# Rescheduling of the GLA gate preparation, the order of Vector work in differential attention, and the spread of expert slots

A Trainium2 kernel in raw Bass, reviewed for correctness before it was run.

## The reference

~~~python
import math
import jax
import jax.numpy as jnp
from jax import lax
import numpy as np
D_MODEL = 1024
BATCH = 1
SEQ = 1024
DEPTH = 1
DA_HEADS = 4
DA_HEAD_DIM = 64
DA_V_DIM = 2 * DA_HEAD_DIM
GLA_HEADS = 4
GLA_DK = 64
GLA_DV = 128
GLA_GATE_RANK = 16
GLA_TAU = 16.0
GLA_CHUNK = 64
MEM_LEN = 256
XA_HEADS = 4
XA_HEAD_DIM = 128
N_BRANCH = 3
PEER_HEADS = 8
PEER_N_KEYS = 128
PEER_N_EXPERTS = PEER_N_KEYS * PEER_N_KEYS
PEER_QDIM = 256
PEER_TOPK = 16
PEER_TOKEN_BLOCK = 128
Q_BLOCK = 128
RMS_EPS = 1e-6
D_IN_PROJ = (3 * DA_HEADS * 2 * DA_HEAD_DIM + 2 * GLA_HEADS * GLA_DK + 2 * GLA_HEADS * GLA_DV + GLA_GATE_RANK + XA_HEADS * XA_HEAD_DIM + N_BRANCH * D_MODEL)
kernel_name = "hybrid_diffattn_gla_memxattn_peer"
def _in_proj_splits():
    sizes = [DA_HEADS * 2 * DA_HEAD_DIM, DA_HEADS * 2 * DA_HEAD_DIM, DA_HEADS * DA_V_DIM,
             GLA_HEADS * GLA_DK, GLA_HEADS * GLA_DK, GLA_HEADS * GLA_DV, GLA_HEADS * GLA_DV, GLA_GATE_RANK,
             XA_HEADS * XA_HEAD_DIM, N_BRANCH * D_MODEL]
    splits, acc = [], 0
    for s in sizes[:-1]:
        acc += s
        splits.append(acc)
    return splits
def _rmsnorm(t, w):
    tf = t.astype(jnp.float32)
    y = tf * lax.rsqrt(jnp.mean(tf * tf, axis=-1, keepdims=True) + RMS_EPS)
    return (y * w.astype(jnp.float32)).astype(t.dtype)
def _alibi_slopes(n_heads):
    return jnp.exp2(-8.0 * jnp.arange(1, n_heads + 1, dtype=jnp.float32) / n_heads)
def _diff_attention(q, k, v, lam, slopes):
    B, H, _, S, d = q.shape
    nblk = S // Q_BLOCK
    kpos = jnp.arange(S, dtype=jnp.int32)
    scale = d ** -0.5
    q_blocks = q.reshape(B, H, 2, nblk, Q_BLOCK, d).transpose(3, 0, 1, 2, 4, 5)
    def block(args):
        q_blk, i = args
        qpos = i * Q_BLOCK + jnp.arange(Q_BLOCK, dtype=jnp.int32)
        dist = qpos[:, None] - kpos[None, :]
        bias = -slopes[:, None, None] * dist.astype(jnp.float32)[None]
        s = jnp.einsum('bhmqd,bhmkd->bhmqk', q_blk, k).astype(jnp.float32) * scale + bias[None, :, None]
        s = jnp.where(dist[None, None, None] >= 0, s, -jnp.inf)
        p = jax.nn.softmax(s, axis=-1)
        w = p[:, :, 0] - lam * p[:, :, 1]
        return jnp.einsum('bhqk,bhkv->bhqv', w.astype(v.dtype), v)
    out = lax.map(block, (q_blocks, jnp.arange(nblk, dtype=jnp.int32)))
    return out.transpose(1, 2, 0, 3, 4).reshape(B, H, S, v.shape[-1])
def _gla(q, k, v, log_a):
    B, S, H, dk = q.shape
    dv = v.shape[-1]
    C = GLA_CHUNK
    n = S // C
    out_dtype = v.dtype
    def to_chunks(t):
        return t.astype(jnp.float32).reshape(B, n, C, H, t.shape[-1]).transpose(1, 0, 3, 2, 4)
    qc, kc, vc, gc = to_chunks(q * (dk ** -0.5)), to_chunks(k), to_chunks(v), to_chunks(log_a)
    causal = jnp.tril(jnp.ones((C, C), dtype=bool))
    def step(state, inp):
        qt, kt, vt, gt = inp
        b = jnp.cumsum(gt, axis=2)
        o_inter = jnp.einsum('bhcd,bhde->bhce', qt * jnp.exp(b), state)
        diff = b[:, :, :, None, :] - b[:, :, None, :, :]
        decay = jnp.exp(jnp.where(causal[:, :, None], diff, -jnp.inf))
        a = jnp.einsum('bhtd,bhsd,bhtsd->bhts', qt, kt, decay)
        o_intra = jnp.einsum('bhts,bhse->bhte', a, vt)
        b_last = b[:, :, -1:, :]
        k_dec = kt * jnp.exp(b_last - b)
        state = state * jnp.exp(b_last[:, :, 0, :])[..., None] + jnp.einsum('bhcd,bhce->bhde', k_dec, vt)
        return state, o_inter + o_intra
    state0 = jnp.zeros((B, H, dk, dv), jnp.float32)
    _, o = lax.scan(step, state0, (qc, kc, vc, gc))
    return o.transpose(1, 0, 3, 2, 4).reshape(B, S, H, dv).astype(out_dtype)
def _mem_attention(q, k, v):
    d = q.shape[-1]
    s = jnp.einsum('bshd,bmhd->bhsm', q, k).astype(jnp.float32) * (d ** -0.5)
    p = jax.nn.softmax(s, axis=-1)
    return jnp.einsum('bhsm,bmhd->bshd', p.astype(v.dtype), v)
def _peer(xn, w_q, sub_keys, expert_u, expert_v):
    B, S, D = xn.shape
    T = PEER_TOKEN_BLOCK
    K = PEER_TOPK
    H = PEER_HEADS
    x_blocks = xn.reshape(-1, T, D)
    def block(xb):
        q = (xb @ w_q).reshape(T, H, 2, PEER_QDIM // 2)
        s = jnp.einsum('thpc,pnc->thpn', q, sub_keys).astype(jnp.float32)
        top_s, top_i = lax.top_k(s, K)
        cand_s = top_s[:, :, 0, :, None] + top_s[:, :, 1, None, :]
        cand_i = top_i[:, :, 0, :, None] * PEER_N_KEYS + top_i[:, :, 1, None, :]
        best_s, best_j = lax.top_k(cand_s.reshape(T, H, K * K), K)
        idx = jnp.take_along_axis(cand_i.reshape(T, H, K * K), best_j, axis=-1)
        g = jax.nn.softmax(best_s, axis=-1)
        u = expert_u[idx]
        v = expert_v[idx]
        act = jax.nn.gelu(jnp.einsum('thkd,td->thk', u, xb).astype(jnp.float32), approximate=False)
        return jnp.einsum('thk,thkd->td', (g * act).astype(xb.dtype), v)
    return lax.map(block, x_blocks).reshape(B, S, D)
def setup_inputs(seed: int = 0) -> dict:
    key = jax.random.key(seed)
    ks = iter(jax.random.split(key, 32))
    L, D = DEPTH, D_MODEL
    f32 = jnp.float32
    def nrm(shape, scale):
        return jax.random.normal(next(ks), shape, f32) * scale
    def gain(shape):
        return 1.0 + 0.02 * jax.random.normal(next(ks), shape, f32)
    da_w = DA_HEADS * DA_V_DIM
    gla_w = GLA_HEADS * GLA_DV
    xa_w = XA_HEADS * XA_HEAD_DIM
    return {
        'x': nrm((BATCH, SEQ, D), 1.0),
        'mem': nrm((BATCH, MEM_LEN, D), 1.0),
        'mix_norm_w': gain((L, D)),
        'w_in': nrm((L, D, D_IN_PROJ), D ** -0.5),
        'da_q_norm_w': gain((L, DA_HEAD_DIM)),
        'da_k_norm_w': gain((L, DA_HEAD_DIM)),
        'da_lambda': nrm((L, 4, DA_HEAD_DIM), 0.1),
        'da_out_norm_w': gain((L, DA_V_DIM)),
        'gla_w_gate': nrm((L, GLA_GATE_RANK, GLA_HEADS * GLA_DK), GLA_GATE_RANK ** -0.5),
        'gla_b_gate': nrm((L, GLA_HEADS * GLA_DK), 0.01),
        'gla_out_norm_w': gain((L, GLA_DV)),
        'mem_norm_w': gain((L, D)),
        'w_mem_kv': nrm((L, D, 2 * xa_w), D ** -0.5),
        'xa_q_norm_w': gain((L, XA_HEAD_DIM)),
        'xa_k_norm_w': gain((L, XA_HEAD_DIM)),
        'w_br_da': nrm((L, da_w, D), da_w ** -0.5),
        'w_br_gla': nrm((L, gla_w, D), gla_w ** -0.5),
        'w_br_xa': nrm((L, xa_w, D), xa_w ** -0.5),
        'w_out': nrm((L, D, D), D ** -0.5),
        'ffn_norm_w': gain((L, D)),
        'peer_w_q': nrm((L, D, PEER_HEADS * PEER_QDIM), D ** -0.5),
        'peer_sub_keys': nrm((L, 2, PEER_N_KEYS, PEER_QDIM // 2), (PEER_QDIM // 2) ** -0.5),
        'peer_u': nrm((L, PEER_N_EXPERTS, D), D ** -0.5),
        'peer_v': nrm((L, PEER_N_EXPERTS, D), 0.1),
    }
def reference(x, mem, mix_norm_w, w_in, da_q_norm_w, da_k_norm_w, da_lambda, da_out_norm_w,
              gla_w_gate, gla_b_gate, gla_out_norm_w, mem_norm_w, w_mem_kv, xa_q_norm_w, xa_k_norm_w,
              w_br_da, w_br_gla, w_br_xa, w_out, ffn_norm_w, peer_w_q, peer_sub_keys, peer_u, peer_v):
    B, S, D = x.shape
    M = mem.shape[1]
    slopes = _alibi_slopes(DA_HEADS)
    splits = _in_proj_splits()
    for l in range(DEPTH):
        xn = _rmsnorm(x, mix_norm_w[l])
        proj = xn @ w_in[l]
        (da_q, da_k, da_v, gl_q, gl_k, gl_v, gl_r, gl_g, xa_q, gate_logits) = jnp.split(proj, splits, axis=-1)
        dq = _rmsnorm(da_q.reshape(B, S, DA_HEADS, 2, DA_HEAD_DIM), da_q_norm_w[l]).transpose(0, 2, 3, 1, 4)
        dk = _rmsnorm(da_k.reshape(B, S, DA_HEADS, 2, DA_HEAD_DIM), da_k_norm_w[l]).transpose(0, 2, 3, 1, 4)
        dv = da_v.reshape(B, S, DA_HEADS, DA_V_DIM).transpose(0, 2, 1, 3)
        lam_init = 0.8 - 0.6 * math.exp(-0.3 * l)
        lvec = da_lambda[l].astype(jnp.float32)
        lam = jnp.exp(jnp.sum(lvec[0] * lvec[1])) - jnp.exp(jnp.sum(lvec[2] * lvec[3])) + lam_init
        o_da = _diff_attention(dq, dk, dv, lam, slopes)
        o_da = (_rmsnorm(o_da, da_out_norm_w[l]) * (1.0 - lam_init)).transpose(0, 2, 1, 3).reshape(B, S, DA_HEADS * DA_V_DIM)
        log_a = jax.nn.log_sigmoid((gl_g @ gla_w_gate[l] + gla_b_gate[l]).astype(jnp.float32)) / GLA_TAU
        o_gla = _gla(gl_q.reshape(B, S, GLA_HEADS, GLA_DK), gl_k.reshape(B, S, GLA_HEADS, GLA_DK),
                     gl_v.reshape(B, S, GLA_HEADS, GLA_DV), log_a.reshape(B, S, GLA_HEADS, GLA_DK))
        o_gla = _rmsnorm(o_gla, gla_out_norm_w[l]).reshape(B, S, GLA_HEADS * GLA_DV) * jax.nn.silu(gl_r)
        mem_n = _rmsnorm(mem, mem_norm_w[l])
        mk, mv = jnp.split(mem_n @ w_mem_kv[l], 2, axis=-1)
        xq = _rmsnorm(xa_q.reshape(B, S, XA_HEADS, XA_HEAD_DIM), xa_q_norm_w[l])
        mk = _rmsnorm(mk.reshape(B, M, XA_HEADS, XA_HEAD_DIM), xa_k_norm_w[l])
        mv = mv.reshape(B, M, XA_HEADS, XA_HEAD_DIM)
        o_xa = _mem_attention(xq, mk, mv).reshape(B, S, XA_HEADS * XA_HEAD_DIM)
        g = jax.nn.sigmoid(gate_logits.astype(jnp.float32)).astype(x.dtype).reshape(B, S, N_BRANCH, D)
        merged = (g[:, :, 0] * (o_da @ w_br_da[l]) + g[:, :, 1] * (o_gla @ w_br_gla[l])
                  + g[:, :, 2] * (o_xa @ w_br_xa[l]))
        x = x + merged @ w_out[l]
        x = x + _peer(_rmsnorm(x, ffn_norm_w[l]), peer_w_q[l], peer_sub_keys[l], peer_u[l], peer_v[l])
    return x
_drawn_inputs = setup_inputs
def setup_inputs(seed=0):
    import zlib
    import numpy as np
    out = dict(_drawn_inputs(seed))
    spreads = {}
    factors = {'mix_norm_w': 3.014,
     'da_q_norm_w': 7.815,
     'da_k_norm_w': 6.785,
     'da_out_norm_w': 49.592,
     'gla_b_gate': 21.89,
     'gla_out_norm_w': 20.088,
     'mem_norm_w': 8.0,
     'xa_q_norm_w': 8.0,
     'xa_k_norm_w': 8.0,
     'ffn_norm_w': 58.279}
    for name, (base, spread) in spreads.items():
        noise = np.random.default_rng([zlib.crc32(name.encode()), seed]).standard_normal(out[name].shape)
        drawn = base * np.exp(spread * noise) if base else spread * noise
        out[name] = jnp.asarray(drawn.astype(out[name].dtype))
    for name, factor in factors.items():
        out[name] = (out[name] * factor).astype(out[name].dtype)
    return out
~~~

## The kernel before

This version passed the check below.

Parts that the change does not touch are left out, as marked.

~~~python
from contextlib import ExitStack
import numpy as np
import concourse.bass as bass
from concourse import mybir
F32 = mybir.dt.float32
U32 = mybir.dt.uint32
ALU = mybir.AluOpType
ACT = mybir.ActivationFunctionType
AX = mybir.AxisListType.X
P = 128
D = 1024
SEQ = 1024
KC = D // P
NT = 2
T = NT * P
STEPS = SEQ // T
EPS = 1e-6
DA_H, DA_D, DA_V = 4, 64, 128
GL_H, GL_K, GL_V, GL_R, GL_TAU = 4, 64, 128, 16, 16.0
CH = 64
SUB = 16
CLAMP = 60.0 * GL_TAU
XA_H, XA_D = 4, 128
HEADS, NKEY, TOPK = 8, 128, 16
LAM_INIT = 0.8 - 0.6 * 1.0
SLOPE = [2.0 ** (-8.0 * (h + 1) / DA_H) for h in range(DA_H)]
MASKED = -1.0e30
LOWEST = -3.0e38
WHOLE, SHORT = 4, 4
CAND = WHOLE * TOPK + (TOPK - WHOLE) * SHORT
C_DAQ, C_DAK, C_DAV = 0, 512, 1024
C_GQK, C_GV, C_GR, C_GG = 1536, 2048, 2560, 3072
C_XQ, C_GATE = 3088, 3600
HALF = 512
K_ID, K_TRI, K_RESET, K_IOTA, K_DIST, K_QS, K_END = 0, 128, 192, 448, 464, 1488, 1496
# ... lines 36 to 48 left out
RANKS = 6
def front(n):
    return [("K", n), ("V", n), ("KT", n, 0), ("KT", n, 1), ("Q", n), ("GQK", n), ("QT", n, 0), ("QT", n, 1)]
def places_of(n):
# ... lines 53 to 71 left out
    if n < STEPS:
        out += [("XT", n + 1, 0), ("XT", n + 1, 1)]
    out += [("WQ", n, 3), ("SC", n, 2), ("SC", n, 3)]
    ranks = [[("R", n, t, i) for i in range(RANKS)] for t in range(NT)]
    if n < STEPS:
# ... lines 77 to 79 left out
NBANK = 3
JOBS = [job for n in range(STEPS + 1) for job in places_of(n) if job[0] != "R"]
PLACE = {job: (i % NBANK, i // NBANK) for i, job in enumerate(JOBS)}
W_BLOCKS = []
# ... lines 84 to 87 left out
for _n in range(1, STEPS + 1):
    if _n == 1:
        for _job, _at in (("K", C_DAK), ("V", C_DAV), ("Q", C_DAQ), ("GQK", C_GQK)):
            need("in", _at, (_job, 1), "cols" if _job == "GQK" else "rows")
    for _job, _at in (("XQ", C_XQ), ("GV", C_GV), ("GR", C_GR)):
        need("in", _at, (_job, _n), "rows")
    for _hf in range(2):
        for _b in range(3):
            need("in", C_GATE + _b * D + _hf * HALF, ("GATE", _n, _hf, _b), "cols")
            need(f"br{_b}", _hf * HALF, ("BR", _n, _hf, _b), "all")
    for _nb in range(2):
        need("out", _nb * HALF, ("WO", _n, _nb), "rows")
    for _j in range(4):
        need("wq", _j * HALF, ("WQ", _n, _j), "cols")
    if _n < STEPS:
        for _job, _at in (("K", C_DAK), ("V", C_DAV), ("Q", C_DAQ), ("GQK", C_GQK)):
            need("in", _at, (_job, _n + 1), "cols" if _job == "GQK" else "rows")
W_SLOTS = 4
W_AT = {(job, part): i for i, (_, _, job, (_, part)) in enumerate(W_BLOCKS)}
W_FIRST = [job for _, _, job, part in W_BLOCKS if part in (("rows", 0), ("cols", 0))]
NORMS = [("MK", 0)] + [(what, n) for n in range(1, STEPS + 1) for what in ("K", "Q", "XQ", "DA", "GLA")]
RING, LAG, LEAD, PUT = 16, 4, 2, 12
DIAGS = 4
NB = HEADS * TOPK
def row_slots(n):
    return 8 if n == STEPS else 4
assert PUT <= RING - DIAGS and NB % RING == 0
SPAN = {"GQK": 14, "QT": 1, "GG": 2, "GL": 2, "XQ": 14, "XQT": 3, "XS": 3, "XPT": 3, "XO": 3, "S": 3, "WT": 1, "OV": 3, "GV": 30, "KD": 3,
        "AT": 5, "GO": 2, "SU": 2, "GR": 14, "OT": 5, "GATE": 15, "BR": 8, "WO": 14, "X2T": 4, "WQ": 15, "SC": 5, "XT": 2,
        "K": 14, "V": 14, "Q": 14, "KT": 1, "R": 5}
BEFORE, SINCE = {}, {}
def spread():
    places = [p for n in range(STEPS + 1) for p in places_of(n)]
    starts = [places.index(("R", m, 1, 0)) for m in range(1, STEPS + 1)]
    for p in places[:starts[0]]:
        BEFORE[p] = SINCE[p] = 0
    for m, (at, end) in enumerate(zip(starts, starts[1:] + [len(places)])):
        total = sum(SPAN[p[0]] for p in places[at:end])
        count = NT * NB if m + 1 < STEPS else RING
        so_far = 0
        for p in places[at:end]:
            SINCE[p] = NT * NB * m + count * so_far / total
            so_far += SPAN[p[0]]
            BEFORE[p] = NT * NB * m + count * so_far / total
spread()
class Picks:
    def __init__(self, slot):
        self.slot, self.done = slot, 0
    def upto(self, job, share=1.0):
        target = int(SINCE[job] + (BEFORE[job] - SINCE[job]) * share + 0.001)
        while self.done < target:
            self.slot(self.done)
            self.done += 1
def build(nc, a):
    with ExitStack() as ctx:
        def sb(name, shape, dt=F32):
            return ctx.enter_context(nc.sbuf_tensor(name, shape, dt))
        def sem(name):
            return ctx.enter_context(nc.semaphore(name))
        consts = sb("consts", [P, K_END])
        ident = consts[:, K_ID:K_TRI]
        tri = consts[:, K_TRI:K_RESET]
        reset = consts[:, K_RESET:K_IOTA]
        iota = consts[:, K_IOTA:K_DIST]
        dist = consts[:, K_DIST:K_QS]
# ... lines 153 to 171 left out
        V = sb("V", [P, SEQ // P, DA_H * DA_V])
        state = sb("state", [P, GL_H, GL_V])
        W = sb("W", [P, W_SLOTS, KC * HALF // 2])
# ... lines 175 to 192 left out
        AREA = 6144
# ... lines 194 to 198 left out
            return x.rearrange(f"p ({' '.join(names)}) -> p {' '.join(names)}", **{c: s for c, s in zip(names[1:], shape[1:])})
        def area(at, *shape):
            assert at + int(np.prod(shape)) <= AREA
            return parts(arena[:, at:at + int(np.prod(shape))], *shape)
        sq = area(AREA - 1024, 1024)
        wT = area(AREA - 1024, SEQ)
        w_rows = W[:, :, :].rearrange("p i n -> p (i n)").rearrange("p (r d) -> p r d", d=D)
        more = row_slots(STEPS) - row_slots(1)
        u_rows = [ub[:, i, :] for i in range(row_slots(1))] + [w_rows[:, i, :] for i in range(more)]
        v_rows = [vb[:, i, :] for i in range(row_slots(1))] + [w_rows[:, more + i, :] for i in range(more)]
        lam_in = area(2048, 4 * DA_D)
        sq_front = area(1024, 1024)
        kn = qn = area(2048, NT, 2 * DA_H, DA_D)
        gqk = area(0, 4, T)
        gb = area(1024, 2, T)
        xq = area(3584, NT, XA_H, XA_D)
        ggT = area(4608, T)[0:GL_R, :]
        xqT = area(1536, XA_H, T)
        px = area(2560, XA_H, T)
        pxT = area(3584, XA_H, 2, P)
        pw = area(1536, 2, SEQ)
        p1 = area(3584, SEQ)
        oda = parts(xs[:, 0, :], NT, DA_H, DA_V)
        ogl = parts(xs[:, 1, :], NT, GL_H, GL_V)
        gqi = area(1536, 2, T)
        gqt = area(2048, 2, T)
        gkt = area(2560, 2, 4, 256)
        gkd = area(4608, 2, T)
        kdT = area(0, NT, 2, P)
        at_s = area(512, NT, 2, GL_H, CH)
        gv = area(AREA - 1024, NT, GL_H * GL_V)
        gr = area(0, NT, GL_H * GL_V)
        oT = [area(4096, 4, T), area(5120, 4, T), oT_xa]
        merged = area(0, KC, T)
        sg = area(2048, 4, T)
        tmp = area(3072, 4, T)
        sc = area(0, NT, 4, NKEY)
        xn2T = area(1024, KC, T)
        qp = area(3072, 2, 4 * T)
        hot = area(0, HEADS // 2, TOPK, TOPK)
        cand = area(3072, HEADS, CAND)
        bv = area(3072 + HEADS * CAND, HEADS, TOPK)
        bj = area(4096, 4, HEADS, TOPK).bitcast(U32)
        tif = area(4608, 16, TOPK)
        bf = sb("bf", [P, 8, HEADS, TOPK])
        tv = area(5120, NT, 16, TOPK)
        ti = area(5632, NT, 16, TOPK).bitcast(U32)
        bank = [ctx.enter_context(nc.psum_tensor(f"bank{i}", [P, 1024], F32)) for i in range(NBANK)]
        acc = ctx.enter_context(nc.psum_tensor("acc", [P, D], F32))
# ... lines 248 to 265 left out
        sig_ready = sem("sig_ready")
        gla_ln = sem("gla_ln")
        gla_args = sem("gla_args")
        gla_exps = sem("gla_exps")
# ... lines 270 to 325 left out
        CONST_LOADS = [
# ... lines 327 to 335 left out
        N_CONST = 16 * len(CONST_LOADS)
# ... lines 337 to 343 left out
        def _(sp):
# ... lines 345 to 374 left out
            load_blocks(("MV", 0))
            sp.wait_ge(*filled(("XT", 0, 1)))
            load_x(1)
            load_blocks(("GQK", 1))
            for n in range(1, STEPS + 1):
                load_blocks(("GATE", n, 0, 0))
                sp.wait_ge(*filled(("OT", n, 1)))
                load_x(n)
                load_blocks(("WO", n, 1))
                sp.wait_ge(*evacuated(("WO", n, 1)))
                for t in range(NT):
                    sp.dma_start(y_tiles[NT * (n - 1) + t], xs[:, t, :]).then_inc(x1_out, 16)
# ... lines 387 to 396 left out
        def _(pool):
# ... lines 398 to 421 left out
            for n in range(1, STEPS + 1):
                first = NT * NB * (n - 1)
                if n == STEPS:
                    pool.wait_ge(*filled(("WQ", n, 3)))
                for i in range(LAG):
                    gather_u(n, first + i, i)
# ... lines 428 to 444 left out
        def _(pe):
# ... lines 446 to 484 left out
            def project_front(n):
                pe.wait_ge(*evacuated(("XT", n, 1)))
                token_major(("K", n), xnT)
                token_major(("V", n), xnT)
# ... lines 489 to 531 left out
            def diff_attention(n):
                us = units()
                def scores(u):
                    t, h = us[u]
                    cols = (NT * (n - 1) + t + 1) * P
                    for m in range(2):
                        picks.upto(("S", n, u, m))
                        ps, full = claim(pe, ("S", n, u, m))
                        if u == 0 and m == 0:
                            pe.wait_ge(*evacuated(("QT", n, 1)))
                            pe.wait_ge(*evacuated(("KT", n, 1)))
                        rows = slice(DA_D * m, DA_D * (m + 1))
                        for c in range(0, cols, HALF):
# ... lines 545 to 563 left out
            def gla(n):
# ... lines 565 to 579 left out
                for c in range(T // CH):
# ... lines 581 to 584 left out
                    if c == 0:
                        pe.wait_ge(*evacuated(("KD", n)))
                        pe.wait_ge(*evacuated(("GV", n)))
                        pe.wait_ge(*(evacuated(("SU", n - 1, T // CH - 1)) if n > 1 else (state_zero, 1)))
                    else:
                        pe.wait_ge(*evacuated(("SU", n, c - 1)))
                    pe.wait_ge(*evacuated(("AT", n, t)))
                    for h in range(GL_H):
                        pe.matmul(ps[tok, h * GL_V:(h + 1) * GL_V], gqi[:, h // 2, c * CH:(c + 1) * CH], state[:, h, :],
# ... lines 594 to 604 left out
            def merge(n):
# ... lines 606 to 608 left out
                for hf in range(2):
                    for b in range(3):
# ... lines 611 to 613 left out
                        pe.wait_ge(s, v)
                        pe.wait_ge(*evacuated(("OT", n, b) if b < 2 else ("XO", n, 1)))
                        for c in range(4):
                            if c:
# ... lines 618 to 625 left out
            def route(n):
                for t in range(NT):
                    turn(("X2T", n, t), [xn2[:, n % 2, t, k * P:(k + 1) * P] for k in range(KC)], [(xn2_ready, NT * (n - 1) + t + 1)])
                def score(j):
                    picks.upto(("SC", n, j))
                    ps, full = claim(pe, ("SC", n, j))
                    pe.wait_ge(*evacuated(("WQ", n, j)))
                    for t in range(NT):
                        for i in range(4):
                            mm = pe.matmul(ps[:, (4 * t + i) * NKEY:(4 * t + i + 1) * NKEY], qp[:, j % 2, i * T + t * P:i * T + (t + 1) * P],
                                           keysT[:, i % 2, :], start=True, stop=True)
                    mm.then_inc(full, 1)
                pe.wait_ge(*evacuated(("X2T", n, 1)))
                for j in range(4):
                    channel_major(("WQ", n, j), xn2T)
# ... lines 641 to 652 left out
            def slot(b):
                if b % (NT * NB):
                    add(b - 1)
            def add(b):
                if b % NB == 0 and b:
                    pe.wait_ge(y_ready, b // NB)
# ... lines 659 to 661 left out
            for n in range(STEPS + 1):
                if n == 0:
                    turn_x(0)
                    pe.wait_ge(*evacuated(("XT", n, 1)))
                    token_major(("MK", 0), xnT)
                    token_major(("MV", 0), xnT)
# ... lines 668 to 692 left out
        def _(act):
# ... lines 694 to 702 left out
            def norm_rows(ready, squares):
                for t in range(NT):
                    act.wait_ge(*ready[t])
                    after(act.activation(squares, xs[:, t, :], ACT.Square, accum_out=st2[:, t:t + 1]))
                act.activation(st2[:, 2:4], st2[:, 0:2], ACT.Sqrt, scale=1.0 / D, bias=eps[:, 0:1]).then_inc(norm_sq, 1)
            def norm_heads(no, job, src, ready, groups, width, squares=sq):
                picks.upto(job)
# ... lines 710 to 713 left out
                act.wait_ge(hn_ss, no)
                act.activation(hs[:, 1, 0:groups], hs[:, 0, 0:groups], ACT.Sqrt, scale=1.0 / width, bias=eps[:, 0:1]).then_inc(hn_rt, 1)
            def square_x(n):
                if n:
                    act.wait_ge(*filled(("MV", 0) if n == 1 else ("GATE", n - 1, 1, 2)))
                norm_rows([(x_in[t], 16 * max(2 * n, 1)) for t in range(NT)], xnT[:, 0:4, :].rearrange("p a b -> p (a b)"))
            def scale_x(n):
                act.wait_ge(norm_rs, n + 1)
                for t in range(NT):
                    act.activation(xs[:, t, :], xs[:, t, :], ACT.Copy, scale=st2[:, 4 + t:5 + t]).then_inc(xhat_ready, 1)
            def project_front(n):
                norm_heads(norm_no("K", n), ("K", n), view(("K", n), 1024), filled(("K", n)), 16, DA_D, sq_front)
# ... lines 726 to 728 left out
                    ranked(n - 1, 0)
                for t in range(NT):
                    copy(("KT", n, t), kT[:, :, (g + t) * P:(g + t + 1) * P], DA_H, P)
                norm_heads(norm_no("Q", n), ("Q", n), view(("Q", n), 1024), filled(("Q", n)), 16, DA_D, sq_front)
                if n > 1:
                    first_gelus(n - 1)
                    ranked(n - 1, 1)
                else:
                    copy(("GQK", n), gqk.rearrange("p a b -> p (a b)"), 1024)
                for t in range(NT):
                    copy(("QT", n, t), qT[:, :, t * P:(t + 1) * P], DA_H, P)
                if n > 1:
                    picks.upto(("R", n - 1, 1, RANKS - 1))
                    act.wait_ge(route_done, NT * (n - 1))
                    copy(("GQK", n), gqk.rearrange("p a b -> p (a b)"), 1024)
            def project(n):
                picks.upto(("GG", n))
                act.wait_ge(*filled(("GG", n)))
                act.activation(ggT, view(("GG", n), T)[0:GL_R, :], ACT.Copy).then_inc(free_sem(("GG", n)), 1)
                picks.upto(("GL", n))
                act.wait_ge(*filled(("GL", n)))
                for hp in range(2):
                    ins = act.activation(gb[:, hp, :], view(("GL", n), 2, T)[:, hp, :], ACT.Identity, bias=b_gate[:, hp:hp + 1])
                ins.then_inc(free_sem(("GL", n)), 1)
                norm_heads(norm_no("XQ", n), ("XQ", n), view(("XQ", n), 1024), filled(("XQ", n)), 8, XA_D)
            def gla_prepare(n):
                a1 = gqi.rearrange("p a b -> p (a b)")
                act.wait_ge(*evacuated(("GL", n)))
                act.wait_ge(*evacuated(("OV", n, 7)))
                after(act.activation(a1, gb.rearrange("p a b -> p (a b)"), ACT.Abs))
                after(act.activation(a1, a1, ACT.Exp, scale=-1.0))
                act.activation(a1, a1, ACT.Ln, bias=1.0).then_inc(gla_ln, 1)
                picks.upto(("GV", n), 0.3)
                act.wait_ge(gla_args, n)
                act.activation(a1, gb.rearrange("p a b -> p (a b)"), ACT.Exp, scale=1.0 / GL_TAU)
                a2 = gqt.rearrange("p a b -> p (a b)")
                act.activation(a2, a2, ACT.Exp, scale=1.0 / GL_TAU)
                a3 = gkt.rearrange("p a b c -> p (a b c)")
                act.activation(a3, a3, ACT.Exp, scale=1.0 / GL_TAU)
                a4 = gkd.rearrange("p a b -> p (a b)")
                act.activation(a4, a4, ACT.Exp, scale=1.0 / GL_TAU)
                picks.upto(("GV", n), 0.6)
                last = gb.rearrange("p a (c s) -> p (a c) s", s=CH)[:, :, CH - 1]
                act.activation(gebl[:, :], last, ACT.Exp, scale=1.0 / GL_TAU).then_inc(gla_exps, 1)
            def memory_attention(n):
                copy(("XQT", n), xqT.rearrange("p a b -> p (a b)"), 1024)
                for t in range(NT):
                    job = ("XS", n, t)
                    picks.upto(job)
                    act.wait_ge(xmax_ready, NT * (n - 1) + t + 1)
                    if t:
                        picks.upto(("XPT", n, t - 1))
                        act.wait_ge(*filled(("XPT", n, t - 1)))
                    for h in range(XA_H):
                        ins = act.activation(px[:, h, :], view(job, XA_H, T)[:, h, :], ACT.Exp, scale=XA_D ** -0.5,
                                             bias=small[:, 4 + h:5 + h], accum_out=small[:, 8 + h:9 + h])
                    ins.then_inc(free_sem(job), 1)
                    copy(("XPT", n, t), pxT.rearrange("p a b c -> p (a b c)"), 1024)
                    copy(("XO", n, t), oT[2][:, :, t * P:(t + 1) * P], 4, P)
            def diff_attention(n):
                us = units()
                def exps(u):
                    t, h = us[u]
                    cols = (NT * (n - 1) + t + 1) * P
                    for m in range(2):
# ... lines 794 to 801 left out
                        dst = pw[:, u % 2, 0:cols] if m == 0 else p1[:, 0:cols]
                        act.activation(dst, view(job, cols), ACT.Exp, scale=SLOPE[h], bias=small[:, 14 + 2 * (u % 2) + m:15 + 2 * (u % 2) + m],
                                       accum_out=small[:, 18 + 2 * (u % 2) + m:19 + 2 * (u % 2) + m]).then_inc(free_sem(job), 1)
                def evacuate(u):
# ... lines 806 to 824 left out
            def merge(n):
                picks.upto(("GR", n))
                act.wait_ge(*filled(("GR", n)))
                act.activation(gr.rearrange("p a b -> p (a b)"), view(("GR", n), 1024), ACT.Sigmoid).then_inc(sig_ready, 1)
                act.wait_ge(*evacuated(("GO", n, T // CH - 1)))
                norm_heads(norm_no("GLA", n), ("GR", n), ogl[:, :, :, :].rearrange("p a b c -> p (a b c)"), evacuated(("GO", n, T // CH - 1)), 8, GL_V)
                copy(("OT", n, 0), oT[0].rearrange("p a b -> p (a b)"), 1024)
                copy(("OT", n, 1), oT[1].rearrange("p a b -> p (a b)"), 1024)
                for i in range(6):
# ... lines 834 to 836 left out
                    if i:
                        act.wait_ge(*evacuated(("BR", n, (i - 1) // 3, (i - 1) % 3)))
                    act.activation(sg.rearrange("p a b -> p (a b)"), view(job, 1024), ACT.Sigmoid).then_inc(free_sem(job), 1)
            def route(n):
# ... lines 841 to 857 left out
            def ranked(n, t):
                picks.upto(("R", n, t, 1))
                act.wait_ge(sm_arg, NT * (n - 1) + t + 1)
                act.activation(bf[:, 4, :, :].rearrange("p a b -> p (a b)"), bf[:, 4, :, :].rearrange("p a b -> p (a b)"), ACT.Exp).then_inc(sm_exp, 1)
            def gelu(b, q):
                hold(act, dot_done, b + 1)
# ... lines 864 to 871 left out
            act.wait_ge(const_ready, 1)
            act.activation(lam[:, 2:4], lam[:, 0:2], ACT.Exp).then_inc(lam_exp, 1)
            for n in range(STEPS + 1):
                if n == 0:
# ... lines 876 to 905 left out
        def _(dve):
            own = [0]
            def after(ins):
                own[0] += 1
                ins.then_inc(dve_own, 1)
                dve.wait_ge(dve_own, own[0])
            def flat(x):
                names = "abcd"[:len(x.shape) - 1]
                return x.rearrange(f"p {' '.join(names)} -> p ({' '.join(names)})")
# ... lines 915 to 920 left out
            def norm_heads(no, src, dst, groups, width, weight, release=None, squares=sq):
                if release is not None:
                    picks.upto(release)
                dve.wait_ge(hn_sq, no)
                dve.tensor_reduce(hs[:, 0, 0:groups], squares.rearrange("p (g d) -> p g d", d=width), AX, ALU.add).then_inc(hn_ss, 1)
                dve.wait_ge(hn_rt, no)
                after(dve.reciprocal(hs[:, 2, 0:groups], hs[:, 1, 0:groups]))
                ins = dve.tensor_tensor(dst, src, wide(hs[:, 2, 0:groups].unsqueeze(2), groups, width), ALU.mult)
                if release is not None:
                    ins.then_inc(free_sem(release), 1)
                    dve.wait_ge(*evacuated(release))
                else:
                    after(ins)
                dve.tensor_tensor(weight[0](dst), weight[0](dst), weight[1], ALU.mult).then_inc(hn_done, 1)
            def grouped(x):
                return x
            def by_tile(x):
                return x.rearrange("p (t g) d -> p t g d", t=NT)
            def heads_of(x):
                return x.rearrange("p a b c -> p (a b) c")
            def take_x(n):
                for t in range(NT):
                    job = ("XT", n, t)
                    picks.upto(job)
                    dve.wait_ge(*filled(job))
                    dve.tensor_tensor(xnT[:, :, t * P:(t + 1) * P], view(job, KC, P), wide(w_cols[:, min(n, 1), :].unsqueeze(2), KC, P),
                                      ALU.mult).then_inc(free_sem(job), 1)
            def keys(n):
                norm_heads(norm_no("K", n), view(("K", n), 16, DA_D), heads_of(kn), 16, DA_D,
                           (grouped, wide(w_k64[:, :].unsqueeze(1), 16, DA_D)), ("K", n), sq_front)
            def queries(n):
                picks.upto(("Q", n))
                dve.wait_ge(*filled(("KT", n, 1)))
                norm_heads(norm_no("Q", n), view(("Q", n), 16, DA_D), heads_of(qn), 16, DA_D,
                           (by_tile, wide(w_qs[:, :, :].unsqueeze(1), NT, 2 * DA_H, DA_D)), ("Q", n), sq_front)
            def project(n):
                norm_heads(norm_no("XQ", n), view(("XQ", n), 8, XA_D), heads_of(xq), 8, XA_D,
                           (grouped, wide(w_xq[:, :].unsqueeze(1), 8, XA_D)), ("XQ", n))
            def gla_prepare(n):
                dve.wait_ge(gla_ln, n)
                after(dve.scalar_tensor_tensor(flat(gqt), flat(gb), 0.0, flat(gqi), ALU.min, ALU.subtract))
                for hp in range(2):
                    ins = dve.tensor_tensor_scan(gb[:, hp, :], reset, gqt[:, hp, :], 0.0, ALU.mult, ALU.add)
                after(ins)
                blocks = gb.rearrange("p a (i s) -> p (a i) s", s=SUB)
                ref = blocks[:, :, SUB // 2]
                dve.tensor_tensor(gqt.rearrange("p a (i s) -> p (a i) s", s=SUB), blocks,
                                  wide(ref.unsqueeze(2), 2 * T // SUB, SUB), ALU.subtract)
                chunks = gb.rearrange("p a (c s) -> p a c s", s=CH)
                for hp in range(2):
                    r = gb[:, hp, :].rearrange("p (c i s) -> p c i s", i=CH // SUB, s=SUB)[:, :, :, SUB // 2]
                    dve.tensor_tensor(gkt[:, hp, :, :].rearrange("p c (i s) -> p c i s", s=CH),
                                      wide(r.unsqueeze(3), T // CH, CH // SUB, CH),
                                      wide(chunks[:, hp, :, :].unsqueeze(2), T // CH, CH // SUB, CH), ALU.subtract)
                c2 = gb.rearrange("p a (c s) -> p (a c) s", s=CH)
                after(dve.tensor_tensor(gkd.rearrange("p a (c s) -> p (a c) s", s=CH), wide(c2[:, :, CH - 1:CH], 2 * T // CH, CH), c2, ALU.subtract))
                picks.upto(("GV", n), 0.3)
                dve.tensor_scalar(flat(gqt), flat(gqt), CLAMP, None, ALU.min)
                dve.tensor_scalar(flat(gkt), flat(gkt), CLAMP, None, ALU.min).then_inc(gla_args, 1)
                picks.upto(("GV", n), 0.6)
                dve.wait_ge(gla_exps, n)
                q = flat(gqk[:, 0:2, :])
                dve.scalar_tensor_tensor(flat(gqi), q, GL_K ** -0.5, flat(gqi), ALU.mult, ALU.mult)
                dve.scalar_tensor_tensor(flat(gqt), q, GL_K ** -0.5, flat(gqt), ALU.mult, ALU.mult)
                for hp in range(2):
                    x = gkt[:, hp, :, :].rearrange("p c (i s) -> p c i s", s=CH)
                    k = gqk[:, 2 + hp, :].rearrange("p (c s) -> p c s", s=CH)
                    dve.tensor_tensor(x, x, wide(k.unsqueeze(2), T // CH, CH // SUB, CH), ALU.mult)
                dve.tensor_tensor(flat(gkd), flat(gkd), flat(gqk[:, 2:4, :]), ALU.mult).then_inc(gla_ops, 1)
            def memory_attention(n):
                for t in range(NT):
# ... lines 992 to 994 left out
                    after(dve.tensor_reduce(small[:, 0:4], view(job, XA_H, T), AX, ALU.max))
                    dve.tensor_scalar(small[:, 4:8], small[:, 0:4], -XA_D ** -0.5, None, ALU.mult).then_inc(xmax_ready, 1)
                    if t:
                        picks.upto(("XO", n, 0))
                    dve.wait_ge(*evacuated(job))
                    after(dve.reciprocal(small[:, 8:12], small[:, 8:12]))
                    dve.tensor_tensor(px, px, wide(small[:, 8:12].unsqueeze(2), XA_H, T), ALU.mult).then_inc(px_ready, 1)
            def diff_attention(n):
                us = units()
                def maxima(u):
# ... lines 1005 to 1007 left out
                    for m in range(2):
                        job = ("S", n, u, m)
                        i = 2 * (u % 2) + m
                        picks.upto(job)
                        dve.wait_ge(*filled(job))
                        ps = view(job, cols)
                        after(dve.tensor_tensor_reduce(out=ps, in0=ps, in1=dist[:, SEQ - P - g * P:SEQ - P - g * P + cols], scale=1.0, scalar=LOWEST,
                                                       op0=ALU.add, op1=ALU.max, accum_out=small[:, 22 + i:23 + i]))
                        dve.tensor_scalar(small[:, 14 + i:15 + i], small[:, 22 + i:23 + i], -SLOPE[h], None, ALU.mult).then_inc(smax_ready, 1)
                def combine(u):
                    t, h = us[u]
                    cols = (NT * (n - 1) + t + 1) * P
                    z = 18 + 2 * (u % 2)
                    dve.wait_ge(*evacuated(("S", n, u, 0)))
                    dve.wait_ge(*evacuated(("S", n, u, 1)))
                    after(dve.reciprocal(small[:, z:z + 2], small[:, z:z + 2]))
                    after(dve.tensor_scalar(p1[:, 0:cols], p1[:, 0:cols], small[:, z + 1:z + 2], lam[:, 0:1], ALU.mult, ALU.mult))
                    w = pw[:, u % 2, 0:cols]
                    dve.scalar_tensor_tensor(w, w, small[:, z:z + 1], p1[:, 0:cols], ALU.mult, ALU.add).then_inc(wgt_ready, 1)
                def values(u):
                    t, h = us[u]
                    job = ("OV", n, u)
                    picks.upto(job)
                    dve.wait_ge(*filled(job))
                    dve.tensor_copy(oda[:, t, h, :], view(job, P)).then_inc(free_sem(job), 1)
                for u in range(len(us)):
                    maxima(u)
                    combine(u)
                    if u:
                        values(u - 1)
                values(len(us) - 1)
            def gla(n):
                picks.upto(("GV", n))
                norm_heads(norm_no("DA", n), heads_of(oda[:, :, :, :]), heads_of(oda[:, :, :, :]), 8, DA_V,
                           (grouped, wide(w_dao[:, :].unsqueeze(1), 8, DA_V)))
                dve.wait_ge(gla_ops, n)
                after(dve.memset(at_s, 0.0))
                for t in range(NT):
                    job = ("AT", n, t)
                    picks.upto(job)
                    dve.wait_ge(*filled(job))
                    ps = view(job, 2, HALF)[:, :, 0:2 * CH].rearrange("p two (hp s) -> p two hp s", s=CH)
                    for c2 in range(2):
                        tok = slice(CH * c2, CH * (c2 + 1))
                        ins = dve.tensor_tensor(at_s[tok, t, c2, :, :].rearrange("p (hp two) s -> p two hp s", two=2), ps[tok, :, :, :],
                                                tri[tok, :].unsqueeze(1).unsqueeze(1).broadcast_to([CH, 2, 2, CH]), ALU.mult)
                    ins.then_inc(free_sem(job), 1)
                for c in range(T // CH):
                    job = ("SU", n, c)
                    picks.upto(job)
                    dve.wait_ge(*filled(job))
                    for h in range(GL_H):
                        i = 4 * (h // 2) + c
                        rows = slice(GL_K * (h % 2), GL_K * (h % 2 + 1))
                        ins = dve.scalar_tensor_tensor(state[rows, h, :], state[rows, h, :], gebl[rows, i:i + 1], view(job, 2, GL_V)[rows, h // 2, :],
                                                       ALU.mult, ALU.add)
                    ins.then_inc(free_sem(job), 1)
                    dve.wait_ge(*evacuated(job))
            def merge(n):
                job = ("GR", n)
                picks.upto(job)
                dve.wait_ge(sig_ready, n)
                g2 = flat(gr)
                dve.tensor_tensor(g2, view(job, 1024), g2, ALU.mult).then_inc(free_sem(job), 1)
                dve.wait_ge(*evacuated(job))
                g3 = gr.rearrange("p t (h d) -> p (t h) d", d=GL_V)
                dve.tensor_tensor(g3, g3, wide(w_glo[:, :].unsqueeze(1), 8, GL_V), ALU.mult).then_inc(gr_ready, 1)
                dve.wait_ge(gr_ready, n)
                norm_heads(norm_no("GLA", n), heads_of(ogl[:, :, :, :]), heads_of(ogl[:, :, :, :]), 8, GL_V,
                           (grouped, gr.rearrange("p t (h d) -> p (t h) d", d=GL_V)))
                for hf in range(2):
                    m = flat(merged[:, 4 * hf:4 * hf + 4, :])
                    for b in range(3):
                        job = ("BR", n, hf, b)
                        picks.upto(("GATE", n, hf, b))
                        dve.wait_ge(*evacuated(("GATE", n, hf, b)))
                        picks.upto(job)
                        dve.wait_ge(*filled(job))
                        dve.tensor_tensor(m if b == 0 else flat(tmp), view(job, 1024), flat(sg), ALU.mult).then_inc(free_sem(job), 1)
                        dve.wait_ge(*evacuated(job))
                        if b:
# ... lines 1089 to 1095 left out
                for nb in range(2):
# ... lines 1097 to 1099 left out
                    x = xs[:, :, nb * HALF:(nb + 1) * HALF]
                    dve.tensor_tensor(x, view(job, NT, HALF), x, ALU.add).then_inc(free_sem(job), 1)
            def top16(values, best, where, between=()):
                for step in range(2):
# ... lines 1104 to 1116 left out
            def route(n):
                picks.upto(("WO", n, 1))
                after(norm_rows(2 * n + 1))
                for t in range(NT):
                    dve.scalar_tensor_tensor(xn2[:, n % 2, t, :], xs[:, t, :], st2[:, 4 + t:5 + t], w_ffn[:, :], ALU.mult, ALU.mult).then_inc(xn2_ready, 1)
                order = [("WQ", n, 2), ("WQ", n, 3), ("SC", n, 3), ("K", n + 1)]
                for j in range(4):
# ... lines 1124 to 1127 left out
                    picks.upto(("SC", n, j))
                    dve.wait_ge(*evacuated(("SC", n, j)))
                    rows = [(t, i) for t in range(NT) for i in range(4)]
                    top16([sc[:, t, i, :] for t, i in rows], [tv[:, t, 4 * j + i, :] for t, i in rows], [ti[:, t, 4 * j + i, :] for t, i in rows],
# ... lines 1132 to 1143 left out
            def rank(n, t):
# ... lines 1145 to 1154 left out
                top16([cand[:, h, :] for h in range(HEADS)], [bv[:, h, :] for h in range(HEADS)], [bj[:, 0, h, :] for h in range(HEADS)])
                dve.tensor_tensor(bf[:, 4, :, :], bv, wide(bv[:, :, 0:1], HEADS, TOPK), ALU.subtract).then_inc(sm_arg, 1)
                part(1)
                dve.tensor_copy(flat(bf[:, 5, :, :]), pos)
# ... lines 1159 to 1187 left out
                dve.tensor_tensor(gw[:, n % 2, t * P:(t + 1) * P].rearrange("p (h k) -> p h k", k=TOPK), bf[:, 4, :, :],
                                  wide(bf[:, 6, :, 1].unsqueeze(2), HEADS, TOPK), ALU.mult).then_inc(route_done, 1)
                dve.wait_ge(route_done, NT * (n - 1) + t + 1)
            def put(n, rel, q):
# ... lines 1192 to 1197 left out
            def weigh(n, rel, q):
# ... lines 1199 to 1202 left out
                dve.tensor_scalar(diag[:, q % DIAGS, :], ident, acts[:, q:q + 1],
                                  gw[:, n % 2, bass.ds(rel, 1)], ALU.mult, ALU.mult).then_inc(diag_ready, 1)
            def begin(n):
                for rel in range(PUT):
# ... lines 1207 to 1218 left out
            def finish(n, t):
                g = NT * (n - 1) + t
                dve.wait_ge(fin_in, 16 * (g + 1))
                dve.wait_ge(rows_added, (g + 1) * NB)
                dve.tensor_tensor(fin[:, :], acc[:, :], fin[:, :], ALU.add).then_inc(y_ready, 1)
            def slot(b):
                n, rel = b // (NT * NB) + 1, b % (NT * NB)
# ... lines 1226 to 1266 left out
def kernel(x, mem, mix_norm_w, w_in, da_q_norm_w, da_k_norm_w, da_lambda, da_out_norm_w,
# ... lines 1268 to 1287 left out
    for name, v in arrays.items():
        feed[f"in_{name}"] = np.ascontiguousarray(v)
        args[name] = nc.dram_tensor(f"in_{name}", v.shape, mybir.dt.from_np(v.dtype), kind="ExternalInput").ap()
    args["y"] = nc.dram_tensor("out_y", (SEQ, D), F32, kind="ExternalOutput").ap()
# ... lines 1292 to 1295 left out
~~~

## The change

The log-sigmoid of the GLA gate and its running sum per chunk move from after differential attention to the projection phase. There ScalarE and VectorE compute them into a new buffer `soft` and into `gb`, so that less work sits between attention and the GLA products. In differential attention VectorE now copies out the previous unit's output before it combines the current unit's two softmaxes, which frees that PSUM bank earlier. The `SPAN` weights for `OT` and `R` are adjusted so that expert slots are spread to match the new timing.

~~~diff
--- before.py
+++ after.py
@@ -112,10 +112,10 @@
 def row_slots(n):
     return 8 if n == STEPS else 4
 assert PUT <= RING - DIAGS and NB % RING == 0
 SPAN = {"GQK": 14, "QT": 1, "GG": 2, "GL": 2, "XQ": 14, "XQT": 3, "XS": 3, "XPT": 3, "XO": 3, "S": 3, "WT": 1, "OV": 3, "GV": 30, "KD": 3,
-        "AT": 5, "GO": 2, "SU": 2, "GR": 14, "OT": 5, "GATE": 15, "BR": 8, "WO": 14, "X2T": 4, "WQ": 15, "SC": 5, "XT": 2,
-        "K": 14, "V": 14, "Q": 14, "KT": 1, "R": 5}
+        "AT": 5, "GO": 2, "SU": 2, "GR": 14, "OT": 3, "GATE": 15, "BR": 8, "WO": 14, "X2T": 4, "WQ": 15, "SC": 5, "XT": 2,
+        "K": 14, "V": 14, "Q": 14, "KT": 1, "R": 6}
 BEFORE, SINCE = {}, {}
 def spread():
     places = [p for n in range(STEPS + 1) for p in places_of(n)]
     starts = [places.index(("R", m, 1, 0)) for m in range(1, STEPS + 1)]
@@ -219,8 +219,9 @@
         pw = area(1536, 2, SEQ)
         p1 = area(3584, SEQ)
         oda = parts(xs[:, 0, :], NT, DA_H, DA_V)
         ogl = parts(xs[:, 1, :], NT, GL_H, GL_V)
+        soft = sb("soft", [P, 2, T])
         gqi = area(1536, 2, T)
         gqt = area(2048, 2, T)
         gkt = area(2560, 2, 4, 256)
         gkd = area(4608, 2, T)
@@ -749,16 +750,16 @@
                 act.wait_ge(*filled(("GL", n)))
                 for hp in range(2):
                     ins = act.activation(gb[:, hp, :], view(("GL", n), 2, T)[:, hp, :], ACT.Identity, bias=b_gate[:, hp:hp + 1])
                 ins.then_inc(free_sem(("GL", n)), 1)
+                act.wait_ge(*evacuated(("GL", n)))
+                ln = soft[:, :, :].rearrange("p a b -> p (a b)")
+                after(act.activation(ln, gb.rearrange("p a b -> p (a b)"), ACT.Abs))
+                after(act.activation(ln, ln, ACT.Exp, scale=-1.0))
+                act.activation(ln, ln, ACT.Ln, bias=1.0).then_inc(gla_ln, 1)
                 norm_heads(norm_no("XQ", n), ("XQ", n), view(("XQ", n), 1024), filled(("XQ", n)), 8, XA_D)
             def gla_prepare(n):
                 a1 = gqi.rearrange("p a b -> p (a b)")
-                act.wait_ge(*evacuated(("GL", n)))
-                act.wait_ge(*evacuated(("OV", n, 7)))
-                after(act.activation(a1, gb.rearrange("p a b -> p (a b)"), ACT.Abs))
-                after(act.activation(a1, a1, ACT.Exp, scale=-1.0))
-                act.activation(a1, a1, ACT.Ln, bias=1.0).then_inc(gla_ln, 1)
                 picks.upto(("GV", n), 0.3)
                 act.wait_ge(gla_args, n)
                 act.activation(a1, gb.rearrange("p a b -> p (a b)"), ACT.Exp, scale=1.0 / GL_TAU)
                 a2 = gqt.rearrange("p a b -> p (a b)")
@@ -953,16 +954,18 @@
                 dve.wait_ge(*filled(("KT", n, 1)))
                 norm_heads(norm_no("Q", n), view(("Q", n), 16, DA_D), heads_of(qn), 16, DA_D,
                            (by_tile, wide(w_qs[:, :, :].unsqueeze(1), NT, 2 * DA_H, DA_D)), ("Q", n), sq_front)
             def project(n):
+                picks.upto(("GL", n))
+                dve.wait_ge(gla_ln, n)
+                after(dve.scalar_tensor_tensor(flat(soft[:, :, :]), flat(gb), 0.0, flat(soft[:, :, :]), ALU.min, ALU.subtract))
+                for hp in range(2):
+                    ins = dve.tensor_tensor_scan(gb[:, hp, :], reset, soft[:, hp, :], 0.0, ALU.mult, ALU.add)
+                after(ins)
                 norm_heads(norm_no("XQ", n), view(("XQ", n), 8, XA_D), heads_of(xq), 8, XA_D,
                            (grouped, wide(w_xq[:, :].unsqueeze(1), 8, XA_D)), ("XQ", n))
             def gla_prepare(n):
-                dve.wait_ge(gla_ln, n)
-                after(dve.scalar_tensor_tensor(flat(gqt), flat(gb), 0.0, flat(gqi), ALU.min, ALU.subtract))
-                for hp in range(2):
-                    ins = dve.tensor_tensor_scan(gb[:, hp, :], reset, gqt[:, hp, :], 0.0, ALU.mult, ALU.add)
-                after(ins)
+                dve.wait_ge(*evacuated(("OV", n, 7)))
                 blocks = gb.rearrange("p a (i s) -> p (a i) s", s=SUB)
                 ref = blocks[:, :, SUB // 2]
                 dve.tensor_tensor(gqt.rearrange("p a (i s) -> p (a i) s", s=SUB), blocks,
                                   wide(ref.unsqueeze(2), 2 * T // SUB, SUB), ALU.subtract)
@@ -1031,11 +1034,11 @@
                     dve.wait_ge(*filled(job))
                     dve.tensor_copy(oda[:, t, h, :], view(job, P)).then_inc(free_sem(job), 1)
                 for u in range(len(us)):
                     maxima(u)
-                    combine(u)
                     if u:
                         values(u - 1)
+                    combine(u)
                 values(len(us) - 1)
             def gla(n):
                 picks.upto(("GV", n))
                 norm_heads(norm_no("DA", n), heads_of(oda[:, :, :, :]), heads_of(oda[:, :, :, :]), 8, DA_V,
~~~

## The check

The check is the build for the chip, then a run in the instruction-level simulator with its race detector on. The run must end, and the outputs must be finite and agree with the reference within bounds. The ways it can end:

A. it passes
B. a data race: two accesses to the same memory (SBUF, PSUM or DRAM) that nothing orders, a PSUM bank conflict among them
C. a semaphore race: a wait that different increments can meet, or an increment or clear that is not ordered with a wait and can change what the wait sees
D. deadlock or hang: instructions wait on each other for ever, whether the build finds the cycle, the simulator stops, or the run times out
E. NaN or inf turns up in an output or on the way
F. wrong values: finite, but they differ from the reference by more than the check allows
G. a read of memory that was never written or still holds another tile's data, or an access out of bounds
H. the build refuses the kernel: no space, an operand or instruction that the hardware rules do not allow, or a check of the builder such as low-precision accumulation
I. the chip stops the program with an error

## The review, before the run

The arena, `gb` and the new `soft`, the handshakes `gla_ln`, `gla_args` and `gla_exps`, the unit order in `diff_attention`, and the slot counts can all break.

**gb.** It is `area(1024, 2, T)`, columns 1024..1536. From the projection to `gla_prepare` the arena users are `gqk` 0..1024, `xq`, `xqT` from 1536, `px`, `pxT`, `pw` 1536..3584, `p1`, `ggT`, and `sq`/`wT` from 5120. None touches it. The old code kept raw logits there over the same span. `sq_front` (1024..2048) is used only for the K and Q norms, before GL. `at_s` (512..1536) is cleared after `gla_ops`, which follows `gla_exps`.

**Order on gb and soft.**
- ScalarE writes `gb` and waits on `evacuated(("GL", n))`. It runs Abs and Exp under `after`, and Ln increments `gla_ln` once per n.
- VectorE waits `gla_ln, n`, so Abs has finished reading `gb` before the scan overwrites it.
- The subtract is in place on `soft`, elementwise, under `after`. The scans end in `after(ins)`.
- The Trainium skill's VectorE page says that same-engine order alone does not protect a read after a write. Every such pair here has a wait.
- ScalarE rewrites `soft` at n+1, after it has waited `gla_args, n`, which VectorE raises after the scan.

**The moved OV wait.** In `gla_prepare` ScalarE no longer waits for OV(n,7). Its first write to `gqi` (1536..2048, old `pw`) follows `act.wait_ge(gla_args, n)`. VectorE raises that only after its own `dve.wait_ge(*evacuated(("OV", n, 7)))`. OV(n,7) implies the transposes of `pw` and the reads of `wT` are done. VectorE's writes to `gqt`, `gkt` and `gkd` follow the same wait. `gqi` no longer holds Ln, and nothing still reads it as such.

**Deadlock in project.** VectorE does `picks.upto(("GL", n))` before the new wait, the same slot target that ScalarE uses before GL. It already had to wait for the XQ squares, which come later than GL in ScalarE's program, so no cycle is added.

**values before combine.** OV(u-1) needs WT(u-1) evacuated, which needs combine(u-1). If PE runs scores(u), WT(u-1), OV(u-1), the banks go S20 after S11, S21 after WT0, WT1 after OV0, OV1 after S20.
- OV0 needs S10 evacuated, hence maxima(1), which still comes first.
- ScalarE's exponentials of unit u need combine(u-1), also earlier.
- Nothing before values(u-1) needs combine(u), unless PE transposed unit u before OV(u-1). Those lines are left out, but the single `wT` makes that unlikely.
- The `small` columns and `p1` keep their order, since combine(u) still precedes maxima(u+1).

**Slots.** All engines use the same `SINCE` and `BEFORE`.
- My estimate of a full segment's total goes from about 580 to 588. `R(m,1,0)` yields 2 slots in both versions, and `R(m,1,1)` 5 instead of 4.
- ScalarE then needs dots to about index 6, and VectorE's dots are 4 ahead from `LAG`.
- If contiguous, the six R places of tile 1 reach about 15 slots instead of 13. That is far from slot 116, where tile 1's rows are first put.
- In the last segment, which seems to hold only the six tile 1 ranks, 16·6/36 equals 16·5/30, so nothing moves. Integer targets are exact at segment ends.

**Numerics.** min(x,0) minus ln(1+exp(-|x|)) and the scan operands are unchanged. Shapes match: `soft` is [P,2,256], as `gb` is.

**Space.** `soft` adds 2 KiB per partition. The Trainium skill's SBUF page gives about 208 KiB usable. A count from visible and guessed buffers lands near 205 KiB before the change, so it probably fits, but narrowly. This deserves the least trust, because the declarations are left out. The hidden PE order in differential attention comes next.

Chances: A 85%, B 3%, C 1%, D 4%, E 1%, F 2%, G 1%, H 3%, I 0%.

Forecast: A

## The result

The version passed the check.

## Which parts matter

Each of these was run through the same check:

- the change without its part at lines 753 to 753 (from `norm_heads(norm_no("XQ", n), ("XQ", n), view(("XQ", n), 1024), filled(`) of the kernel before: deadlocked ("DeadlockException: Deadlock detected! / simulate(): machine quiescent with 36 timeline(s) still parked — deadlock: /   core 0 I-105: parked on SemWait { wait: SyncWait { sync_type: semaphore, id: 113, ant_name: Some("w_half"), wait_mode: sem_ge_imm, wait_value: Some(8), wait_reg: None }, receive_overhead_ns: 0 }")
- the change without its part at lines 756 to 760 (from `act.wait_ge(*evacuated(("GL", n)))`) of the kernel before: failed with a data race ("RaceCondition: Single-core race (core 0) / WRITE(arena) without proper synchronization with prior op WRITE(arena) which is Activation instruction #73, but this WRITE is only synchronized with Activation instructions through #72. / Prior Instruction I-13225 : ACT Activation wait:S[act_own]>=8 out=[dt.float32@arena_set+1536:[[6144, 128], [1, 512]]] in=[dt.float32@arena_set+1536:[[6144, 128], [1, 512]], 1, 1, 0] func=ActivationFunctionType.Ln  update:S[gla_ln]++1")
- the change without its part at lines 960 to 1038 (from `dve.wait_ge(gla_ln, n)`) of the kernel before: produced NaN or inf ("NonfiniteError: bank2 has 1 nan elements, 0.006103515625%")

## Why

**One producer for `gla_ln` per trip, posted before VectorE needs it.** VectorE's `project(n)` now stops, after `picks.upto(("GL", n))`, at `dve.wait_ge(gla_ln, n)`, and its `norm_heads` for XQ follows. ScalarE's `project(n)` runs Abs, Exp and Ln on `soft`, with `.then_inc(gla_ln, 1)` on the Ln, and only then enters its own `norm_heads`. That function stops at `act.wait_ge(hn_ss, no)` until VectorE has reduced the squares.

- With the new ScalarE block left out, the five old lines in `gla_prepare` stay deleted, so no visible line increments `gla_ln`. By the code, VectorE stops at its wait ahead of `norm_heads`, and ScalarE then stops at `hn_ss`.
- That run deadlocked with 36 timelines parked. The one printed is on `w_half`, which no printed line of the kernel names, so the link from there back to `gla_ln` is inferred.
- A smaller slip would be the Ln placed after ScalarE's `norm_heads`. ScalarE would wait at `hn_ss` ahead of its Ln, while VectorE waited for that Ln ahead of its reduction. Not run.

**Removing the old Ln from `gqi`.** In the old code the chain Ln, `gla_ln`, VectorE, `gla_args` also ordered the Ln write of `a1` before the Exp that writes `a1` next. The new `gla_prepare` on VectorE has no `gla_ln` wait, so `gla_args` says nothing about a Ln issued there.

- With the old lines kept, the race detector named a Ln writing `arena_set+1536`, which is `gqi`. It reported a later arena write ordered only through #72, not #73.
- The later write is not named. The next one in ScalarE's code is the Exp into `a1`.
- That variant would also post `gla_ln` twice per trip, so the value n would no longer mean trip n.

**One running sum only.** `gb` must be summed exactly once. The new `project` reads raw `gb`, subtracts into `soft` and scans back into `gb`. After its OV wait, `gla_prepare` then starts at `blocks`.

- With the part at 960 to 1038 left out, the old subtraction and scan run again, on a `gb` that is already summed and a `gqi` that no longer holds the logarithm. That run gave a NaN in `bank2`.
- Overflow in the products of exponentials is a likely route. The message does not show it.
- The same part also holds the OV wait and the new order of `combine` and `values`, so this run does not separate the three.

**`gb` and `soft` in between.** `gb` occupies arena columns 1024 to 1536. The visible buffers used between projection and `gla_prepare` start at 1536 or later, or end at 1024 or earlier. The Abs reads `gb` only after `act.wait_ge(*evacuated(("GL", n)))`. The scan overwrites `gb` only after `gla_ln`. ScalarE's next write of `soft` comes after `act.wait_ge(gla_args, n)`, which VectorE posts after `after(ins)` on the scans.

**The attention space.** ScalarE's write of `gqi` over `pw` follows `gla_args`. VectorE posts that after `values(7)`, which already waited for OV(n,7) to be filled, and after `dve.wait_ge(*evacuated(("OV", n, 7)))`. The second wait adds that the copy into `oda` has ended. Whether it is needed is not run.

**Unit order.** `values(u - 1)` needs `combine(u - 1)`, which ran one trip earlier. It needs nothing from `combine(u)` unless PE transposes unit u first. The full version ran to its end, which settles this for the hidden PE order.

The `SPAN` change, the new declaration, VectorE's new block in `project` and the `combine` order have no run of their own. Both new blocks name `soft`, so the declaration is needed. The evidence does not show whether the `SPAN` change or the `combine` order matters.

## On a chip

The Trainium skill's ScalarE page reports measured Exp errors of up to 165 ULP on the chip; whether the simulator's Exp and Ln match the chip's tables is not shown. Nothing shown says whether the reordering saves time on a chip.

## The review in hindsight

The forecast was right. What decided it was tracing each handshake across the move instead of only the moved lines.

- "VectorE waits `gla_ln, n`, so Abs has finished reading `gb` before the scan overwrites it" fixes the order on `gb`.
- The deadlock paragraph noted that ScalarE's squares come later than GL in its program. The run without the ScalarE block shows how much hangs on that producer.
- "`gqi` no longer holds Ln, and nothing still reads it as such" is the point that two of the partial runs probe, by keeping the old Ln or the old consumer.

The OV argument, which rested on the new `evacuated` wait, held; `dve.wait_ge(*filled(job))` in `values(7)` also stands earlier in VectorE's program and covers PE's transposes and products. One step said less than it could: the removed Ln was treated as dead data. The review did not say that `gla_ln` followed by `gla_args` had also ordered that Ln before the Exp on the same buffer, which is why deleting it is required. This does not change the verdict.

The space figure near 205 KiB was marked as partly guessed. The build accepted the kernel.

## What to carry to other kernels

When a producer moves to an earlier phase, check that the old producer and the old consumer are both gone, and that the new producer stands ahead of any wait its own engine shares with the consumer. The partial runs show a deadlock, a race and a NaN from half-moved versions. A semaphore that carried data may also have ordered two writes on one engine, so list every pair it ordered before its wait is moved.
